# A change to a kernel

A Trainium2 kernel in Tile for eight cores. Each change is traced through the code before it is run; then its result is given, and at the end why.

## The reference

~~~python
import math
import jax, jax.numpy as jnp
from jax import lax
import numpy as np
D_MODEL = 1024
BATCH = 1
SEQ = 256
DEPTH = 2
N_EVEN = (DEPTH + 1) // 2
N_ODD = DEPTH // 2
D_FF = 2816
N_MOD = 9
EPS = 1e-6
ATT_HEADS = 4
ATT_QK_DIM = 64
ATT_V_DIM = 2 * ATT_QK_DIM
QK_COLS = ATT_HEADS * 2 * ATT_QK_DIM
ATT_WIDTH = ATT_HEADS * ATT_V_DIM
Q_BLOCK = 128
POOL_WINDOWS = (2, 4, 8, 16)
POOL_GROUPS = len(POOL_WINDOWS)
POOL_WIDTH = D_MODEL // 2
POOL_GROUP_DIM = POOL_WIDTH // POOL_GROUPS
AB_IN_WIDTH = 2 * QK_COLS + ATT_WIDTH + POOL_WIDTH
MIX_WIDTH = ATT_WIDTH + POOL_WIDTH
CONV_WIDTH = D_MODEL
CONV_K = 3
kernel_name = "hybrid_diffattn_pool_shortconv_macaron_adaln"
def rmsnorm(x, g):
    xf = x.astype(jnp.float32)
    y = xf * lax.rsqrt(jnp.mean(xf * xf, axis=-1, keepdims=True) + EPS)
    return (y * g.astype(jnp.float32)).astype(x.dtype)
def modulated_norm(x, g, shift, scale):
    return rmsnorm(x, g) * (1 + scale) + shift
def swiglu(h, wg, wu, wd):
    return (jax.nn.silu(h @ wg) * (h @ wu)) @ wd
def diff_attention(q1, q2, k1, k2, v, lam):
    b, h, s, _ = q1.shape
    nb = s // Q_BLOCK
    scale = ATT_QK_DIM ** -0.5
    kpos = jnp.arange(s)
    def blocks(q):
        return q.reshape(b, h, nb, Q_BLOCK, q.shape[-1]).transpose(2, 0, 1, 3, 4)
    def one_block(args):
        qa, qb, i = args
        qpos = i * Q_BLOCK + jnp.arange(Q_BLOCK)
        mask = kpos[None, :] <= qpos[:, None]
        def probs(q, k):
            sc = jnp.einsum('bhqd,bhkd->bhqk', q, k).astype(jnp.float32) * scale
            sc = jnp.where(mask, sc, -jnp.inf)
            return jax.nn.softmax(sc, axis=-1)
        w = probs(qa, k1) - lam * probs(qb, k2)
        return jnp.einsum('bhqk,bhkd->bhqd', w.astype(v.dtype), v)
    out = lax.map(one_block, (blocks(q1), blocks(q2), jnp.arange(nb)))
    return out.transpose(1, 2, 0, 3, 4).reshape(b, h, s, v.shape[-1])
def multiscale_pool(u, pool_w, pool_scale):
    b, s, _ = u.shape
    uf = u.astype(jnp.float32).reshape(b, s, POOL_GROUPS, POOL_GROUP_DIM)
    cs = jnp.cumsum(uf, axis=1)
    t = jnp.arange(s)
    outs = []
    for g, w in enumerate(POOL_WINDOWS):
        csg = cs[:, :, g]
        lagged = jnp.pad(csg, ((0, 0), (w, 0), (0, 0)))[:, :s]
        cnt = jnp.minimum(t + 1, w).astype(jnp.float32)[None, :, None]
        outs.append((csg - lagged) / cnt - uf[:, :, g])
    d = jnp.stack(outs, axis=2)
    y = jnp.einsum('bsgc,gcd->bsgd', d, pool_w.astype(jnp.float32))
    y = y.reshape(b, s, POOL_WIDTH) * pool_scale.astype(jnp.float32)
    return y.astype(u.dtype)
def attn_pool_mixer(h, layer_idx, w_in, qk_g, lq1, lk1, lq2, lk2, subln_g, pool_w, pool_scale, w_out):
    b, s, _ = h.shape
    proj = h @ w_in
    q, k, v, u = jnp.split(proj, [QK_COLS, 2 * QK_COLS, 2 * QK_COLS + ATT_WIDTH], axis=-1)
    q = rmsnorm(q.reshape(b, s, ATT_HEADS, 2, ATT_QK_DIM), qk_g[0]).transpose(0, 2, 3, 1, 4)
    k = rmsnorm(k.reshape(b, s, ATT_HEADS, 2, ATT_QK_DIM), qk_g[1]).transpose(0, 2, 3, 1, 4)
    v = v.reshape(b, s, ATT_HEADS, ATT_V_DIM).transpose(0, 2, 1, 3)
    lam_init = 0.8 - 0.6 * math.exp(-0.3 * layer_idx)
    f32 = jnp.float32
    lam = (jnp.exp(jnp.sum(lq1.astype(f32) * lk1.astype(f32)))
           - jnp.exp(jnp.sum(lq2.astype(f32) * lk2.astype(f32))) + lam_init)
    o = diff_attention(q[:, :, 0], q[:, :, 1], k[:, :, 0], k[:, :, 1], v, lam)
    o = rmsnorm(o, subln_g) * (1 - lam_init)
    o = o.transpose(0, 2, 1, 3).reshape(b, s, ATT_WIDTH)
    p = multiscale_pool(u, pool_w, pool_scale)
    return jnp.concatenate([o, p], axis=-1) @ w_out
def short_conv_mixer(h, w_in, conv_w, w_out):
    b_gate, c_gate, xin = jnp.split(h @ w_in, 3, axis=-1)
    v = c_gate * xin
    s = v.shape[1]
    vp = jnp.pad(v, ((0, 0), (CONV_K - 1, 0), (0, 0)))
    y = conv_w[0] * vp[:, 0:s]
    for j in range(1, CONV_K):
        y = y + conv_w[j] * vp[:, j:j + s]
    return (b_gate * y) @ w_out
def setup_float32(seed: int = 0) -> dict:
    key = jax.random.key(0)
    ks = jax.random.split(key, 24)
    f32 = jnp.float32
    def nrm(k, shape, scale):
        return jax.random.normal(k, shape, f32) * scale
    D = D_MODEL
    return {
        "x": nrm(ks[0], (BATCH, SEQ, D), 1.0),
        "c": nrm(ks[1], (BATCH, D), 1.0),
        "norm_g": 1.0 + nrm(ks[2], (DEPTH, 3, D), 0.05),
        "w_ada": nrm(ks[3], (DEPTH, D, N_MOD * D), D ** -0.5),
        "b_ada": nrm(ks[4], (DEPTH, N_MOD * D), 0.02),
        "ffn_wg": nrm(ks[5], (DEPTH, 2, D, D_FF), D ** -0.5),
        "ffn_wu": nrm(ks[6], (DEPTH, 2, D, D_FF), D ** -0.5),
        "ffn_wd": nrm(ks[7], (DEPTH, 2, D_FF, D), D_FF ** -0.5),
        "w_in_ab": nrm(ks[8], (N_EVEN, D, AB_IN_WIDTH), D ** -0.5),
        "qk_norm_g": 1.0 + nrm(ks[9], (N_EVEN, 2, ATT_QK_DIM), 0.05),
        "lambda_q1": nrm(ks[10], (N_EVEN, ATT_QK_DIM), 0.1),
        "lambda_k1": nrm(ks[11], (N_EVEN, ATT_QK_DIM), 0.1),
        "lambda_q2": nrm(ks[12], (N_EVEN, ATT_QK_DIM), 0.1),
        "lambda_k2": nrm(ks[13], (N_EVEN, ATT_QK_DIM), 0.1),
        "subln_g": 1.0 + nrm(ks[14], (N_EVEN, ATT_V_DIM), 0.05),
        "pool_w": nrm(ks[15], (N_EVEN, POOL_GROUPS, POOL_GROUP_DIM, POOL_GROUP_DIM), POOL_GROUP_DIM ** -0.5),
        "pool_scale": 1.0 + nrm(ks[16], (N_EVEN, POOL_WIDTH), 0.1),
        "w_out_ab": nrm(ks[17], (N_EVEN, MIX_WIDTH, D), MIX_WIDTH ** -0.5),
        "w_in_c": nrm(ks[18], (N_ODD, D, 3 * CONV_WIDTH), D ** -0.5),
        "conv_w": nrm(ks[19], (N_ODD, CONV_K, CONV_WIDTH), CONV_K ** -0.5),
        "w_out_c": nrm(ks[20], (N_ODD, CONV_WIDTH, D), CONV_WIDTH ** -0.5),
    }
def reference_float32(x, c, norm_g, w_ada, b_ada, ffn_wg, ffn_wu, ffn_wd, w_in_ab, qk_norm_g,
              lambda_q1, lambda_k1, lambda_q2, lambda_k2, subln_g, pool_w, pool_scale,
              w_out_ab, w_in_c, conv_w, w_out_c):
    b = x.shape[0]
    c_act = jax.nn.silu(c)
    for l in range(DEPTH):
        mod = (c_act @ w_ada[l] + b_ada[l]).reshape(b, N_MOD, 1, D_MODEL)
        sh1, sc1, g1, sh2, sc2, g2, sh3, sc3, g3 = [mod[:, i] for i in range(N_MOD)]
        h = modulated_norm(x, norm_g[l, 0], sh1, sc1)
        x = x + 0.5 * g1 * swiglu(h, ffn_wg[l, 0], ffn_wu[l, 0], ffn_wd[l, 0])
        h = modulated_norm(x, norm_g[l, 1], sh2, sc2)
        if l % 2 == 0:
            e = l // 2
            m = attn_pool_mixer(h, l, w_in_ab[e], qk_norm_g[e], lambda_q1[e], lambda_k1[e],
                                lambda_q2[e], lambda_k2[e], subln_g[e], pool_w[e],
                                pool_scale[e], w_out_ab[e])
        else:
            o = l // 2
            m = short_conv_mixer(h, w_in_c[o], conv_w[o], w_out_c[o])
        x = x + g2 * m
        h = modulated_norm(x, norm_g[l, 2], sh3, sc3)
        x = x + 0.5 * g3 * swiglu(h, ffn_wg[l, 1], ffn_wu[l, 1], ffn_wd[l, 1])
    return x
_drawn_inputs = setup_float32
def setup_float32(seed=0):
    import zlib
    import numpy as np
    out = dict(_drawn_inputs(seed))
    spreads = {}
    factors = {'qk_norm_g': 4.14, 'lambda_q1': 8.0, 'lambda_q2': 3.016, 'subln_g': 2.844}
    for name, (base, spread) in spreads.items():
        noise = np.random.default_rng([zlib.crc32(name.encode()), seed]).standard_normal(out[name].shape)
        drawn = base * np.exp(spread * noise) if base else spread * noise
        out[name] = __import__('jax').numpy.asarray(drawn.astype(out[name].dtype))
    for name, factor in factors.items():
        out[name] = (out[name] * factor).astype(out[name].dtype)
    return out
def setup_inputs():
    return {k: jnp.asarray(v).astype(jnp.bfloat16) for k, v in setup_float32(0).items()}
def reference(**inputs):
    out = reference_float32(**{k: v.astype(jnp.float32) for k, v in inputs.items()})
    return jax.tree.map(lambda v: v.astype(jnp.bfloat16), out)
~~~

## The kernel

This version passes the check below. Parts that the changes do not touch are left out, as marked.

~~~python
import math
import numpy as np
import ml_dtypes
import concourse.bass as bass
from concourse import mybir
BF = mybir.dt.bfloat16
F32 = mybir.dt.float32
ALU = mybir.AluOpType
AF = mybir.ActivationFunctionType
AX = mybir.AxisListType
GROUPS = [list(range(8))]
ALL = ("core_a", "core_b", "hbm")
EPS = 1e-6
LAM_INIT = 0.8 - 0.6 * math.exp(-0.3 * 0)
NEG = -1e30
ENG = mybir.EngineType
C_MASK, C_MSA, C_MSB, C_MPB, C_BLK, C_STK, C_END = 0, 256, 320, 384, 448, 576, 640
def _const_tables():
    tab = np.zeros((8, 128, C_END), np.float32)
    p = np.arange(128)[:, None]
    for pid in range(8):
        h, j = pid // 2, pid % 2
# ... lines 23 to 33 left out
        tab[pid, :, C_STK:C_STK + 64] = (p % 64) == i
    return tab.astype(ml_dtypes.bfloat16), np.eye(128).astype(ml_dtypes.bfloat16)
def input_shard_spec():
    return {
        "x": (None, None, ALL),
        "norm_g": (None, None, ALL),
# ... lines 40 to 48 left out
def kernel(tc, ins, outs):
# ... lines 50 to 54 left out
    with tc.sbuf_pool(name="wt", bufs=1) as W, tc.sbuf_pool(name="sb", bufs=2) as S, \
# ... lines 56 to 58 left out
        V, A, T, G = nc.vector, nc.scalar, nc.tensor, nc.gpsimd
# ... lines 60 to 62 left out
        bada = W.tile([18, 1024], BF, name="bada")
        pr1 = W.tile([32, 128], BF, name="pr1")
# ... lines 65 to 70 left out
        wa = [W.tile([128, 9216], BF, name=f"wa{l}") for l in range(2)]
        wg = {(l, f): W.tile([128, 8, 352], BF, name=f"wg{l}{f}") for l in range(2) for f in range(2)}
        wu = {(l, f): W.tile([128, 8, 352], BF, name=f"wu{l}{f}") for l in range(2) for f in range(2)}
        wd = {(l, f): W.tile([128, 3, 1024], BF, name=f"wd{l}{f}") for l in range(2) for f in range(2)}
        wqk = W.tile([128, 8, 2, 128], BF, name="wqk")
        wvu = W.tile([128, 8, 2, 128], BF, name="wvu")
        wpool = W.tile([128, 128], BF, name="wpool")
        woab = W.tile([128, 8, 128], BF, name="woab")
        wc = W.tile([128, 8, 3, 128], BF, name="wc")
        woc = W.tile([128, 8, 128], BF, name="woc")
        pieces = []
        def piece(us, out, in_, i=0):
            pieces.append((us, out, in_, i))
        def p_up(key, w, src):
            for q in range(4):
                piece(0.54, w[key][:, 2 * q:2 * q + 2, :],
                      ins[src][key[0], key[1], q * 256:q * 256 + 256].rearrange("(t p) n -> p t n", p=128))
        def p_dn(l, f):
            for k in range(3):
                rows = 128 if k < 2 else 96
                piece(0.78, wd[l, f][0:rows, k, :], ins["ffn_wd"][l, f, k * 128:k * 128 + rows])
        def p_ada(l, i0, i1):
            for i in range(i0, i1):
                piece(0.78, wa[l][:, i * 1024:i * 1024 + 1024],
                      ins["w_ada"][l, bass.ds(pid * 128, 128), i * 1024:i * 1024 + 1024], i)
# ... lines 96 to 100 left out
        def p_sq(dst, src):
            for q in range(2):
                piece(0.73, dst[:, 4 * q:4 * q + 4], src[:, 4 * q:4 * q + 4])
# ... lines 104 to 121 left out
        p_dn(1, 1)
        bank, last = [0.0], [None]
        def feed(us, ev=None):
            bank[0] += us
            last[0] = ev
            while pieces and bank[0] > 0.3:
                t, out, in_, _ = pieces.pop(0)
                d = ld(out=out, in_=in_)
                if ev is not None:
                    tc.add_manual_dep(d.ins, ev.ins.name, sync_dep, reason="load pacing")
                bank[0] -= t
        def need(*tiles):
            def waiting():
                return any(p_[1].tensor is t_[:].tensor or p_[1].tensor.name == t_[:].tensor.name
                           for p_ in pieces for t_ in tiles)
            while waiting():
                feed(max(0.0, 0.31 - bank[0]), last[0])
        ad = A.dma_start
        c8 = W.tile([128, 8], BF, name="c8")
        ad(out=c8[:], in_=ins["c"].rearrange("o (p t) -> p (o t)", t=8))
        xr = W.tile([128, 2, 128], BF, name="xr")
        ad(out=xr[:], in_=ins["x"][0].rearrange("(b p) f -> p b f", p=128))
        idt = W.tile([128, 128], BF, name="idt")
        ad(out=idt[:], in_=id_d[:])
        pr2 = W.tile([32, 128], BF, name="pr2")
        V.memset(pr2[:], 0.0)
        w0c = W.tile([128, 8, 2, 128], BF, name="w0c")
# ... lines 149 to 154 left out
        ccol = W.tile([128, 1], BF, name="ccol")
        tab = W.tile([128, C_END], BF, name="tab")
# ... lines 157 to 159 left out
        def start_chain(n, ev=None):
            while len(chain) < n:
                t, out, in_, _ = pieces.pop(0)
                d = ld(out=out, in_=in_)
                if len(chain) >= 5:
                    tc.add_manual_dep(d.ins, chain[-4].ins.name, sync_dep, reason="load pacing")
                elif ev is not None:
                    tc.add_manual_dep(d.ins, ev.ins.name, sync_dep, reason="load pacing")
                chain.append(d)
        start_chain(1)
        def load_pr2():
            gd(out=pr2[0:3, :], in_=ins["conv_w"][0])
            gd(out=pr2[3:4, :], in_=ins["pool_scale"][:, :])
            gd(out=pr2[4:5, :], in_=ins["subln_g"][:, :])
            for s in range(2):
                gd(out=pr2[5:7, s * 64:s * 64 + 64], in_=ins["qk_norm_g"][0])
            for i, n in enumerate(("lambda_q1", "lambda_k1", "lambda_q2", "lambda_k2")):
                gd(out=pr2[7 + i:8 + i, 0:64], in_=ins[n][:, :])
        ident = idt[:]
        blk = tab[:, C_BLK:C_BLK + 128]
        wide = W.tile([128, 512], BF, name="wide")
        V.memset(wide[:], 1.0)
        ones = wide[:, 0:128]
        def warm(dst, n):
            d = dst.rearrange("p a b -> p (a b)") if len(dst.shape) == 3 else dst
            for _ in range(n):
                mm(d, ones, wide[:, 0:d.shape[1]], start=True, stop=True)
        negh = W.tile([128, 1], F32, name="negh")
        V.memset(negh[:], -0.5)
        epst = W.tile([128, 1], F32, name="epst")
        V.memset(epst[:], EPS)
        early = W.tile([128, 64], BF, name="early")
# ... lines 192 to 194 left out
        vbuf = W.tile([128, 258], BF, name="vbuf")
        V.memset(vbuf[:, 0:2], 0.0)
        coef = W.tile([128, 1], F32, name="coef")
        V.memset(coef[:], 1.0)
        class Exchange:
            def __init__(self, stream, dsts):
                self.cm = tc.collective(replica_groups=GROUPS, shared_outs=dsts, sems=len(dsts), stream=stream)
                self.cc, self.i = self.cm.__enter__(), 0
            def send(self, dst, src, kind, pattern):
                r = self.cc.sems[self.i]
                self.i += 1
                inc = self.cc.remote_dma_broadcast_einops(dst, src, remote_sem=r, **{kind: pattern})
                self.cc.wait_inc(r, inc, acquire=[dst])
                if self.i == len(self.cc.sems):
                    self.cm.__exit__(None, None, None)
        ex = [None]
        def allgather(dst, src):
            ex[0].send(dst, src, "repeat", "R p f -> S p R f")
        def alltoall(dst, src):
            ex[0].send(dst, src, "rearrange", "R p S f -> S p R f")
        def split(dst_hl, src):
            V.tensor_copy(dst_hl[0], src)
            V.tensor_tensor(dst_hl[1], src, dst_hl[0], ALU.subtract)
        spin = PU.tile([128, 512], F32, tag="u", name="spin")
        warm(spin[:], 6)
        cf = W.tile([128, 9], F32, name="cf")
        A.activation(cf[:, 0:8], c8[:], AF.Silu)
        chl = W.tile([128, 9, 2], BF, name="chl")
        split((chl[:, 0:8, 0], chl[:, 0:8, 1]), cf[:, 0:8])
        par = W.tile([128, 64], F32, name="par")
        identf = W.tile([128, 128], F32, name="identf")
        pt_ps = PM.tile([128, 32], BF, tag="m")
        x32 = W.tile([128, 2, 128], F32, name="x32")
        xps = [PM.tile([128, 128], BF, tag="m", name="xp") for hb in range(2)]
        for hb in range(2):
# ... lines 230 to 232 left out
        modv = [W.tile([128, 9], F32, name=f"modv{l}") for l in range(2)]
        avec, gvec, shv = {}, {}, {}
        def derive(l, i0, i1, tmp):
            def v0():
                V.tensor_tensor(modv[l][:, i0:i1], tmp, par[:, l * 9 + i0:l * 9 + i1], ALU.add)
            def v1():
                for s in range(3):
                    if i0 <= 3 * s + 2 < i1:
                        g = gvec[l, s] = W.tile([128, 1], F32, name=f"g{l}{s}")
                        V.tensor_scalar(g[:], modv[l][:, 3 * s + 2:3 * s + 3], 1.0 if s == 1 else 0.5, None, ALU.mult)
            def v15():
                for s in range(3):
                    if i0 <= 3 * s + 1 < i1:
                        a = avec[l, s] = W.tile([128, 1], F32, name=f"a{l}{s}")
                        V.scalar_tensor_tensor(a[:], modv[l][:, 3 * s + 1:3 * s + 2], 1.0,
                                               par[:, 18 + l * 3 + s:19 + l * 3 + s], ALU.add, ALU.mult)
                for s in range(3):
                    if i0 <= 3 * s < i1:
                        v = shv[l, s] = W.tile([128, 2], BF, name=f"sh{l}{s}")
                        V.tensor_copy(v[:, 0:1], modv[l][:, 3 * s:3 * s + 1])
                return v2()
            def v2():
                for s in range(3):
                    if i0 <= 3 * s < i1:
                        v = shv[l, s]
                        return V.tensor_tensor(v[:, 1:2], modv[l][:, 3 * s:3 * s + 1], v[:, 0:1], ALU.subtract)
            return [v0, v1, v15]
        def mods_mm(l, i0, i1):
            n = i1 - i0
            while any(p_[1].tensor.name == wa[l][:].tensor.name and p_[3] < i1 for p_ in pieces):
                feed(max(0.0, 0.31 - bank[0]), last[0])
            ps = PM.tile([128, 8, n, 2], F32, tag="m", name="mods")
            for i in range(n):
                for m in range(8):
                    col = (i0 + i) * 1024 + m * 128
                    mm(ps[:, m, i, :], wa[l][:, col:col + 128], chl[:, 8, :], start=True, stop=True)
            return ps
        def mods_pack(ps, dst, n):
            f = S.tile([128, 8, n], F32, tag=f"msum{n}", bufs=1, name="msum")
            V.tensor_reduce(f[:], ps[:], AX.X, ALU.add)
            V.tensor_copy(dst[:, :, 0:n], f[:])
            return V.tensor_tensor(dst[:, :, n:2 * n], f[:], dst[:, :, 0:n], ALU.subtract)
        def mods_get(l, i0, i1, src):
            n = i1 - i0
            tmp = S.tile([128, n], F32, tag=f"mtmp{l}{i0}", bufs=1, name="mtmp")
            def v():
                V.tensor_reduce(tmp[:], src().rearrange("p s (z i) -> p i s z", z=2), AX.XY, ALU.add)
            return [v] + derive(l, i0, i1, tmp[:])
        ST = ("A", "B")
        class Half:
            pass
        nop = lambda: None
        hv = [Half(), Half()]
        for h_ in hv:
            h_.msg, h_.rn, h_.yq, h_.rqs, h_.fq = None, [], [], [], []
        def open_ex(stream, what):
            dsts = []
            for w in what.split():
# ... lines 291 to 295 left out
                if w[0] == "r":
                    h.rn.append((S.tile([128, 8, 136], BF, tag="rcv" + n, name="rcv" + n), 128 + int(w[2:] or 0)))
                    dsts.append(h.rn[-1][0][:, :, 0:h.rn[-1][1]])
                elif w[0] == "q":
                    h.rqs.append(S.tile([128, 8, 64], BF, tag=f"rcvq{len(h.rqs)}", bufs=1, name="rcvq"))
                    dsts.append(h.rqs[-1][:])
                elif w[0] == "g":
                    h.fq.append(S.tile([64, 8, 128], BF, tag=f"finq{len(h.fq)}", bufs=1, name="finq"))
                    dsts.append(h.fq[-1][:])
                elif w[0] == "y":
                    h.yq.append(S.tile([128, 8, 131], BF, tag="y" + n, name="y" + n))
                    dsts.append(h.yq[-1][:])
                else:
                    h.fin = S.tile([128, 8, 128], BF, tag="y" + n, name="fin" + n)
                    dsts.append(h.fin[:])
            ex[0] = Exchange(stream, dsts)
        def y_sq(hb):
            h = hv[hb]
            h.sq = S.tile([128, 128], BF, tag="sq", name="sq")
            A.activation(h.sq[:], x32[:, hb, :], AF.Square)
        def y_msg(hb, l, s, eng):
            h = hv[hb]
            if h.msg is None:
                h.msg = S.tile([128, 131], BF, tag=f"ymsg{hb}", name="ymsg")
            (G if eng is A else V).tensor_copy(h.msg[:, 128:130], shv[l, s][:])
            if eng is A:
                return A.activation(h.msg[:, 0:128], x32[:, hb, :], AF.Copy, scale=avec[l, s][:])
            return V.tensor_scalar(h.msg[:, 0:128], x32[:, hb, :], avec[l, s][:], None, ALU.mult)
        def y_sp(hb):
            h = hv[hb]
            if h.msg is None:
                h.msg = S.tile([128, 131], BF, tag=f"ymsg{hb}", name="ymsg")
            h.sp = PM.tile([128, 1], F32, tag="m", name="sp")
            mm(h.sp[:], h.sq[:], ones[:, 0:1], start=True, stop=True)
        def y_ss(hb):
            h = hv[hb]
            h.ssev = V.tensor_scalar(h.msg[:, 130:131], h.sp[:], 1.0 / 1024, EPS / 8, ALU.mult, ALU.add)
        def y_sum(hb):
            y_sp(hb)
            y_ss(hb)
        def y_send(hb, us=1.4):
            h = hv[hb]
            h.yn = h.yq.pop(0)
            allgather(h.yn[:], h.msg[:])
            h.msg = None
            feed(us, h.ssev)
        def norm(hb):
            h = hv[hb]
            h.y = h.yn
            ss = S.tile([128, 1], F32, tag="ss")
            V.tensor_reduce(ss[:], h.y[:, :, 130], AX.X, ALU.add)
            h.rc = S.tile([128, 1], F32, tag=f"rc{hb}")
            nc.gpsimd.tensor_tensor(h.rc[:], ss[:], negh[:], ALU.pow)
        def norm_bcast(hb):
            h = hv[hb]
            rp = PM.tile([128, 128], F32, tag="m")
            mm(rp[:], h.rc[:].broadcast_to([128, 128]), identf[:], start=True, stop=True)
            h.rb = S.tile([128, 128], F32, tag=f"rb{hb}")
            A.copy(h.rb[:], rp[:])
        def rb2(hb, rows, n):
            return hv[hb].rb[0:rows].rearrange("p (o f) -> p o f", o=1).broadcast_to([rows, n, 128])
        bias_t = {(l, f): W.tile([128, 3, 2], F32, name=f"bu{l}{f}") for l in range(2) for f in range(2)}
        def up_mm(l, f, hb, mt, gi, alone=False, mid=None):
            h = hv[hb]
            n = 130 if hb == 0 else 128
            rows = 128 if mt < 2 else 96
            if gi == 0:
                h.ps[mt] = PU.tile([128, 2, 132], F32, tag="u", name="ups")
            elif alone:
                h.ps[mt] = PM.tile([128, 2, 132], F32, tag="m", name="ups")
            w = (wg, wu)[gi][l, f]
            need(w)
            for k in range(8):
                if k == 4 and mid is not None:
                    mid()
                mm(h.ps[mt][0:rows, 0 if alone else gi, 0:n], w[:, k, mt * 128:mt * 128 + rows], h.y[:, k, 0:n],
                   start=k == 0, stop=k == 7)
        def up_t(l, f, hb, mt, gi=None):
            h = hv[hb]
            rows = 128 if mt < 2 else 96
            b = bias_t[l, f]
            if gi != 1:
                h.t[mt] = S.tile([128, 2, 128], BF, tag="t", bufs=3, name="t")
                h.sg[mt] = S.tile([128, 128], BF, tag="sg", bufs=3, name="sg")
            t, ps = h.t[mt], h.ps[mt]
            def silu():
                A.activation(h.sg[mt][0:rows], t[0:rows, 0, :], AF.Silu, bias=b[0:rows, mt, 0:1])
            if gi is None:
                if hb == 0:
                    V.tensor_reduce(b[0:rows, mt, :], ps[0:rows, :, 128:130], AX.X, ALU.add)
                V.tensor_tensor(t[0:rows], ps[0:rows, :, 0:128], rb2(hb, rows, 2), ALU.mult)
                silu()
            else:
                if hb == 0:
                    V.tensor_reduce(b[0:rows, mt, gi:gi + 1], ps[0:rows, 0, 128:130], AX.X, ALU.add)
                V.tensor_tensor(t[0:rows, gi, :], ps[0:rows, 0, 0:128], h.rb[0:rows], ALU.mult)
                if gi == 0:
                    silu()
        def up_act(l, f, hb, mt):
            h = hv[hb]
            rows = 128 if mt < 2 else 96
            V.scalar_tensor_tensor(h.act[0:rows, mt, :], h.t[mt][0:rows, 1, :], bias_t[l, f][0:rows, mt, 1:2],
                                   h.sg[mt][0:rows], ALU.add, ALU.mult)
        def down(l, f, hb, mods=None, ysum=lambda: None, ysend=lambda: None, nxt=None, us=2.8, late=lambda: None, mods_late=False, mp=None, y_late=False, nf=True):
            h = hv[hb]
            w = wd[l, f]
            need(w)
            n = 2 * (mods[2] - mods[1]) if mods else 0
            snd = S.tile([128, 8, 136], BF, tag=f"snd{hb}")
            dn = [PD.tile([128, 4, 128], F32, tag=f"d{q}", name=f"d{q}") for q in range(2)]
            if not y_late:
                ysum()
                ysend()
            if mods and not mods_late and mp is None:
                mp = mods_mm(*mods)
            for k in range(3):
                rows = 128 if k < 2 else 96
                for m in range(8):
                    if y_late and k == 1 and m == 4:
                        y_sp(1 - hb)
                    mm(dn[m // 4][:, m % 4, :], w[0:rows, k, m * 128:m * 128 + 128], h.act[0:rows, k, :],
                       start=k == 0 and m % 4 == 0, stop=k == 2, skip_group_check=True)
                if k == 1:
                    up_t(l, f, hb, 2, 1)
                    if y_late:
                        y_ss(1 - hb)
                        ysend()
                    up_act(l, f, hb, 2)
                    late()
                    if mods and not mods_late:
                        mods_pack(mp, snd[:, :, 128:128 + n], n // 2)
            if nxt is not None and nf:
                norm(nxt)
            V.tensor_copy(snd[:, 0:4, 0:128], dn[0][:])
            ev = A.copy(snd[:, 4:8, 0:128], dn[1][:])
            if nxt is not None and not nf:
                norm(nxt)
            def send():
                e = mods_pack(mods_mm(*mods), snd[:, :, 128:128 + n], n // 2) if mods_late else ev
                h.rcv, w_ = h.rn.pop(0)
                assert w_ == 128 + n
                alltoall(h.rcv[:, :, 0:128 + n], snd[:, :, 0:128 + n])
                feed(us, e)
            if mods_late:
                h.send = send
            else:
                send()
        def down_last(l, f, hb):
            h = hv[hb]
            w = wd[l, f]
            need(w)
            dn = [PD.tile([128, 8, 64], F32, tag=f"d{q}", name=f"d{q}") for q in range(2)]
            snd = [S.tile([128, 8, 64], BF, tag=f"sndq{q}", bufs=1, name="sndq") for q in range(2)]
            for k in range(3):
                rows = 128 if k < 2 else 96
                for c in range(2):
                    for m in range(8):
                        mm(dn[c][:, m, :], w[0:rows, k, m * 128:m * 128 + 128], h.act[0:rows, k, c * 64:c * 64 + 64],
                           start=k == 0 and m == 0, stop=k == 2, skip_group_check=True)
                if k == 1:
                    up_t(l, f, hb, 2, 1)
                    up_act(l, f, hb, 2)
            A.copy(snd[0][:], dn[0][:])
            alltoall(h.rqs[0][:], snd[0][:])
            V.tensor_copy(snd[1][:], dn[1][:])
            alltoall(h.rqs[1][:], snd[1][:])
        def final_half0(hb, c, n):
            hv[hb].fps = hv[hb].fps if c else []
            ps = fill("m", 128, n, "fps")[0:64]
            mm(ps, x32[:, hb, c * 64:c * 64 + 64], identf[:], start=True, stop=False)
            hv[hb].fps.append(ps)
        def final_half(hb, c):
            h = hv[hb]
            ps = h.fps[c]
            for r in range(8):
                mm(ps, h.rqs[c][:, r, :], dgl[:], start=False, stop=r == 7)
            msg = S.tile([64, 128], BF, tag=f"fmsg{c}", bufs=1, name="fmsg")
            V.tensor_copy(msg[:], ps)
            allgather(h.fq[c][:], msg[:])
        def out_half(hb, c):
            t0 = hb * 128 + c * 64
            ld(out=outs[0][0, t0:t0 + 64, :], in_=hv[hb].fq[c][:].rearrange("p r f -> p (r f)"))
        def update(l, s, hb, ps):
            V.scalar_tensor_tensor(x32[:, hb, :], ps, gvec[l, s][:], x32[:, hb, :], ALU.mult, ALU.add)
        def reduce(hb):
            h = hv[hb]
            h.ups = PM.tile([128, 512], F32, tag="m", name="rd")
            for r in range(8):
                mm(h.ups[:, 0:128], ident, h.rcv[:, r, 0:128], start=r == 0, stop=r == 7)
        def ffn_half(l, f, hb, red, upd, ym, ysum, ysend, opn, g_first=False, mods=None, get=(), hooks=(), nxt=None, us=2.8, late=lambda: None, red_late=False, nf=True, last=False):
            h = hv[hb]
            h.ps, h.t, h.sg = [None] * 3, [None] * 3, [None] * 3
            h.act = S.tile([128, 3, 128], BF, tag=f"act{hb}")
            hooks, get = list(hooks) + [nop] * 4, list(get) + [nop] * 5
            if g_first:
                norm(hb)
                y_msg(1, 0, 0, V)
                y_send(1, 0)
                opn()
                for mt in range(3):
                    up_mm(l, f, hb, mt, 0)
                norm_bcast(hb)
                hooks[0]()
                for mt in range(3):
                    if mt == 2:
                        up_t(l, f, hb, 2, 0)
                    up_mm(l, f, hb, mt, 1, mt == 2)
                    if mt < 2:
                        up_t(l, f, hb, mt)
                    if mt == 1:
                        up_act(l, f, hb, 0)
                up_act(l, f, hb, 1)
                down(l, f, hb, mods, nxt=nxt, us=us, mods_late=True)
                return
            if red_late:
                up_mm(l, f, hb, 0, 0, mid=hooks[0])
                up_mm(l, f, hb, 0, 1)
                hooks[1]()
                norm_bcast(hb)
                hooks[2]()
                up_mm(l, f, hb, 1, 0)
                up_mm(l, f, hb, 1, 1)
                up_t(l, f, hb, 0)
                up_t(l, f, hb, 1)
                up_act(l, f, hb, 0)
                up_mm(l, f, hb, 2, 0)
                up_t(l, f, hb, 2, 0)
                up_act(l, f, hb, 1)
                up_mm(l, f, hb, 2, 1, True)
                mp = mods_mm(*mods) if mods else None
                red()
                upd()
                ym()
                down(l, f, hb, mods, ysum, lambda: (ysend(), opn()), nxt, us, late, mp=mp, y_late=True, nf=nf)
                return
            up_mm(l, f, hb, 0, 0)
            hooks[0]()
            up_mm(l, f, hb, 0, 1)
            hooks[1]()
            norm_bcast(hb)
            hooks[3]()
            up_t(l, f, hb, 0)
            up_mm(l, f, hb, 1, 0)
            hooks[2]()
            up_mm(l, f, hb, 1, 1)
            for g in get[:3]:
                g()
            red()
            up_t(l, f, hb, 1)
            get[3]()
            upd()
            up_act(l, f, hb, 0)
            up_act(l, f, hb, 1)
            ym()
            up_mm(l, f, hb, 2, 0)
            up_t(l, f, hb, 2, 0)
            up_mm(l, f, hb, 2, 1, True)
            if last:
                down_last(l, f, hb)
                return
            down(l, f, hb, mods, ysum, lambda: (ysend(), opn()), nxt, us, late, nf=nf)
        kt = W.tile([128, 2, 128], F32, name="kt")
        vt = W.tile([128, 2, 2, 128], BF, name="vt")
        bqk = W.tile([128, 2], F32, name="bqk")
        bv = W.tile([128, 1], F32, name="bv")
        lam1 = W.tile([128, 1], F32, name="lam1")
        lps = W.tile([128, 2], F32, name="lps")
        le = W.tile([128, 2], F32, name="le")
        gg = W.tile([128, 1], F32, name="gg")
        gs = W.tile([128, 1], F32, name="gs")
        def mix_params1():
            p2 = PM.tile([128, 32], BF, tag="m")
            T.transpose(p2[:], pr2[:], ident[0:32, 0:32])
            V.tensor_copy(par[:, 32:64], p2[:])
            pl = S.tile([128, 2], BF, tag="lam", bufs=1)
            lv = par[:, 39:43].rearrange("p (a b) -> p a b", b=2)
            V.tensor_tensor(pl[:], lv[:, :, 0], lv[:, :, 1], ALU.mult)
            V.tensor_tensor(gg[:], par[:, 37:38], par[:, 38:39], ALU.mult)
            V.tensor_scalar(gs[:], par[:, 36:37], 1.0 - LAM_INIT, None, ALU.mult)
            return pl
        def mix_params1b(pl):
            lp = PM.tile([128, 2], F32, tag="m")
            mm(lp[:], ones, pl[:], start=True, stop=True)
            V.tensor_copy(lps[:], lp[:])
        def mix_params2():
            A.preload_act_table_set("natural_log_exp_and_others")
        def mix_params3():
            V.scalar_tensor_tensor(coef[64:128], le[64:128, 1:2], -LAM_INIT, le[64:128, 0:1], ALU.add, ALU.subtract)
            V.tensor_tensor(lam1[:], le[:, 1:2], le[:, 0:1], ALU.subtract)
            V.tensor_scalar(lam1[:], lam1[:], 1.0 - LAM_INIT, None, ALU.add)
        def rs_ln(ss_ps, n, cols, tag):
            lnv = S.tile([128, cols], F32, tag=f"ln{tag}", name="lnv")
            A.activation(lnv[:], ss_ps, AF.Ln, scale=1.0 / n, bias=epst[:])
            return lnv
        def rs_exp(lnv, cols, tag):
            r = S.tile([128, cols], F32, tag=f"rs{tag}", name="rsv")
            A.activation(r[:], lnv[:], AF.Exp, scale=-0.5)
            return r
        def ab_qk(hb, ci, k0=0, k1=8):
            h = hv[hb]
            n = 130 if hb == 0 else 128
            need(wqk, wvu, wpool, tab)
            if ci == 1 and k0 == 0:
                h.qk = PU.tile([128, 2, 132], F32, tag="u", name="qk")
            for k in range(k0, k1):
                mm(h.qk[:, ci, 0:n], wqk[:, k, ci, :], h.y[:, k, 0:n], start=k == 0, stop=k == 7)
        def ab_vu(hb, k0=0, k1=8):
            h = hv[hb]
            if k0 == 0:
                h.vu = PU.tile([128, 256], F32, tag="u", name="vu")
            for k in range(k0, k1):
                mm(h.vu[:], h.y[:, k, 0:128], wvu[:, k].rearrange("p c n -> p (c n)"), start=k == 0, stop=k == 7)
        def ab_bias_mm():
            h = hv[0]
            h.bps = PM.tile([128, 2], F32, tag="m", name="bps")
            for k in range(8):
                mm(h.bps[:], wvu[:, k, 0, :], h.y[:, k, 128:130], start=k == 0, stop=k == 7)
        def ab_bias():
            V.tensor_reduce(bv[:], hv[0].bps[:], AX.X, ALU.add)
            V.tensor_tensor(bv[:], bv[:], lam1[:], ALU.mult)
        def ab_t(hb, us=0):
            h = hv[hb]
            if hb == 0:
                V.tensor_reduce(bqk[:], h.qk[:, :, 128:130], AX.X, ALU.add)
            t = h.qt = S.tile([128, 2, 128], F32, tag="qkt", name="qkt")
            feed(us, V.tensor_tensor(t[:], h.qk[:, :, 0:128], rb2(hb, 128, 2), ALU.mult))
            h.sqk = S.tile([128, 192], BF, tag="sqk", name="sqk")
            h.tq = S.tile([128, 64], F32, tag="tq", name="tq")
            V.tensor_scalar(h.tq[:], t[:, 0, bass.ds(j64, 64)], bqk[:, 0:1], None, ALU.add)
        def ab_t2(hb):
            h = hv[hb]
            A.activation(h.sqk[:, 64:192], h.qt[:, 1, :], AF.Square, bias=bqk[:, 1:2])
            A.activation(h.sqk[:, 0:64], h.tq[:], AF.Square)
        def ab_rs(hb, n):
            h = hv[hb]
            sp = fill("m", 192, n, "spq")
            mm(sp, blk, h.sqk[:], start=True, stop=True)
            h.rq = rs_exp(rs_ln(sp, 64, 192, "qk"), 192, "qk")
        def ab_qkn(hb):
            h = hv[hb]
            h.qh = S.tile([128, 64], F32, tag="qh", name="qh")
            V.scalar_tensor_tensor(kt[:, hb, :], h.qt[:, 1, :], bqk[:, 1:2], h.rq[:, 64:192], ALU.add, ALU.mult)
            V.scalar_tensor_tensor(h.qh[:], h.tq[:], gg[:], h.rq[:, 0:64], ALU.mult, ALU.mult)
        def ab_v(hb):
            h = hv[hb]
            V.tensor_scalar(vt[:, hb].rearrange("p c n -> p (c n)"), h.vu[:], h.rc[:], None, ALU.mult)
        def ab_sc(hb, n=0):
            h = hv[hb]
            nk = (hb + 1) * 128
            h.sc = fill("m", nk, n, "sc")
            ktf = kt[:].rearrange("p b n -> p (b n)")
            for s in range(2):
                rr = slice(64 * s, 64 * s + 64)
                mm(h.sc[rr, :], h.qh[rr, :], ktf[rr, 0:nk], start=True, stop=True)
        def ab_sm(hb):
            h = hv[hb]
            nk = (hb + 1) * 128
            sm = S.tile([128, nk], F32, tag=f"sm{hb}", name="sm")
            nmx = S.tile([128, 1], F32, tag="nmx", name="nmx")
            ev = V.tensor_tensor_reduce(sm[:], h.sc, tab[:, C_MASK + 256 - nk:C_MASK + 256], -0.125, 3e38,
                                        ALU.add, ALU.min, nmx[:])
            feed((1.4, 0)[hb], ev)
            h.pe = S.tile([128, nk], F32, tag=f"pe{hb}", name="pe")
            h.den = S.tile([128, 1], F32, tag=f"den{hb}", name="den")
            A.activation(h.pe[:], sm[:], AF.Exp, bias=nmx[:], scale=-1.0, accum_out=h.den[:])
        def ab_cm(hb):
            h = hv[hb]
            rd = S.tile([128, 1], F32, tag="rd", name="rden")
            V.reciprocal(rd[:], h.den[:])
            h.cm = S.tile([128, 64], F32, tag="cm", name="cm")
            V.tensor_scalar(h.cm[:], tab[:, C_STK:C_STK + 64], rd[:], coef[:], ALU.mult, ALU.mult)
        def ab_pool1(hb, n=0):
            h = hv[hb]
            h.omsg = S.tile([128, 128], BF, tag=f"omsg{hb}", name="omsg")
            h.dp = fill("m", 64, n, "dp")
            if hb == 0:
                mm(h.dp, vt[:, 0, 1, :], tab[:, C_MSA:C_MSA + 64], start=True, stop=True)
            else:
                mm(h.dp, vt[:, 0, 1, :], tab[:, C_MPB:C_MPB + 64], start=True, stop=False)
                mm(h.dp, vt[:, 1, 1, :], tab[:, C_MSB:C_MSB + 64], start=False, stop=True)
        def ab_pool2(hb):
            h = hv[hb]
            h.ds = S.tile([128, 64], BF, tag="ds", name="ds")
            V.tensor_copy(h.ds[:], h.dp)
        def ab_pool3(hb):
            h = hv[hb]
            h.pp = PM.tile([128, 64], F32, tag="m", name="pp")
            mm(h.pp[:], wpool[:], h.ds[:], start=True, stop=True)
        def ab_pool4(hb):
            h = hv[hb]
            V.tensor_scalar(h.omsg[:, 64:128], h.pp[:], par[:, 35:36], None, ALU.mult)
        def ab_wp(hb, n):
            h = hv[hb]
            wp = fill("m", 128, n, "wp").rearrange("p (a b) -> p a b", b=64)
            for b in range(hb + 1):
                mm(wp[:, b, :], h.pe[:, b * 128:b * 128 + 128], h.cm[:], start=True, stop=True)
            h.wt = S.tile([128, 2, 64], BF, tag="wt", name="wt")
            V.tensor_copy(h.wt[:, 0:hb + 1, :], wp[:, 0:hb + 1, :])
        def ab_op(hb):
            h = hv[hb]
            op = PM.tile([128, 64], F32, tag="m", name="op")
            for b in range(hb + 1):
                mm(op[:], vt[:, b, 0, :], h.wt[:, b, :], start=b == 0, stop=b == hb)
            h.so = S.tile([128, 64], BF, tag="so", name="so")
            A.activation(h.so[:], op[:], AF.Square, bias=bv[:])
            h.og = S.tile([128, 64], F32, tag="og", name="og")
            V.tensor_scalar(h.og[:], op[:], bv[:], gs[:], ALU.add, ALU.mult)
        def ab_sp2(hb):
            h = hv[hb]
            sp2 = PM.tile([128, 64], F32, tag="m", name="sp2")
            mm(sp2[:], ones, h.so[:], start=True, stop=True)
            h.ro = rs_exp(rs_ln(sp2[:], 128, 64, "o"), 64, "o")
        def ab_omsg(hb, us):
            h = hv[hb]
            ev = V.tensor_tensor(h.omsg[:, 0:64], h.og[:], h.ro[:], ALU.mult)
            h.rcv = h.rn.pop(0)[0]
            allgather(h.rcv[:, :, 0:128], h.omsg[:])
            feed(us, ev)
        def ab_out2(hb):
            h = hv[hb]
            need(woab)
            h.ups = PM.tile([128, 512], F32, tag="m", name="rd")
            for k in range(8):
                part, hd = k // 4, k % 4
                mm(h.ups[:, 0:128], woab[:, k, :], h.rcv[:, 2 * hd:2 * hd + 2, part * 64:part * 64 + 64],
                   start=k == 0, stop=k == 7)
        bc = W.tile([128, 3], F32, name="bc")
        dcw = W.tile([128, 3, 128], BF, name="dcw")
        def c_params():
            for jj in range(3):
                V.tensor_scalar(dcw[:, jj, :], ident, par[:, 32 + jj:33 + jj], None, ALU.mult)
        def c_proj(hb, mid=nop):
# ... lines 728 to 731 left out
            for gi, grp in enumerate(((1, 2), (0,))):
                ps = PU.tile([128, 2, 132], F32, tag="u", name="cps")
                h.cps.append(ps)
                for q, ci in enumerate(grp):
# ... lines 736 to 739 left out
                    if q == 0:
                        mid()
                        mid = nop
        def c_t(hb, gi):
            h = hv[hb]
            ps, g0, ng = ((h.cps[0], 1, 2), (h.cps[1], 0, 1))[gi]
            if gi == 0:
                h.ct = S.tile([128, 3, 128], F32, tag="ct", name="ct")
            if hb == 0:
                V.tensor_reduce(bc[:, g0:g0 + ng], ps[:, 0:ng, 128:130], AX.X, ALU.add)
            V.tensor_tensor(h.ct[:, g0:g0 + ng, :], ps[:, 0:ng, 0:128], rb2(hb, 128, ng), ALU.mult)
            if gi == 0:
                h.xi = S.tile([128, 128], F32, tag="cxi", name="cxi")
                V.tensor_scalar(h.xi[:], h.ct[:, 2, :], bc[:, 2:3], None, ALU.add)
        def c_v(hb):
            h = hv[hb]
            o = 2 + hb * 128
            V.scalar_tensor_tensor(vbuf[:, o:o + 128], h.ct[:, 1, :], bc[:, 1:2], h.xi[:], ALU.add, ALU.mult)
        def c_conv(hb):
            h = hv[hb]
            h.cv = PM.tile([128, 128], F32, tag="m", name="cv")
            o = hb * 128
            for jj in range(3):
                mm(h.cv[:], dcw[:, jj, :], vbuf[:, o + jj:o + jj + 128], start=jj == 0, stop=jj == 2)
        def c_omsg(hb):
            h = hv[hb]
            h.omsg = S.tile([128, 128], BF, tag=f"omsg{hb}", name="omsg")
            ev = V.scalar_tensor_tensor(h.omsg[:], h.ct[:, 0, :], bc[:, 0:1], h.cv[:], ALU.add, ALU.mult)
            h.rcv = h.rn.pop(0)[0]
            allgather(h.rcv[:, :, 0:128], h.omsg[:])
            feed((0, 2.5)[hb], ev)
        def c_out(hb):
            h = hv[hb]
            h.ups = PM.tile([128, 512], F32, tag="m", name="rd")
            if hb == 0:
                warm(h.ups[:], 2)
            for k in range(8):
                need(woc)
                mm(h.ups[:, 0:128], woc[:, k, :], h.rcv[:, k, 0:128], start=k == 0, stop=k == 7)
        dgl = W.tile([128, 128], BF, name="dgl")
        def final(hb, n):
            h = hv[hb]
            ps = fill("m", 128, n, "fps")
            mm(ps, x32[:, hb, :], identf[:], start=True, stop=False)
            for r in range(8):
                mm(ps, h.rcv[:, r, 0:128], dgl[:], start=False, stop=r == 7)
            msg = S.tile([128, 128], BF, tag=f"omsg{hb}")
            V.tensor_copy(msg[:], ps)
            allgather(h.fin[:], msg[:])
        class steps:
            def __init__(self, l, s, hb, mm_=reduce, eng=A, us=1.4):
                nl, ns = (l, s + 1) if s < 2 else (l + 1, 0)
                self.red = lambda: mm_(hb)
                def upd():
                    update(l, s, hb, hv[hb].ups[:, 0:128])
                    y_sq(hb)
                self.upd = upd
                self.ym = lambda: y_msg(hb, nl, ns, eng)
                self.ysum = lambda: y_sum(hb)
                self.ysend = lambda: y_send(hb, us)
            def all(self):
                return self.red, self.upd, self.ym, self.ysum, self.ysend
        def rget(l, i0, i1, hb):
            h = hv[hb]
            return mods_get(l, i0, i1, lambda: h.rcv[:, :, 128:128 + 2 * (i1 - i0)])
        mrcv = S.tile([128, 8, 8], BF, tag="mrcv", bufs=1)
        msnd = S.tile([128, 8, 8], BF, tag="msnd", bufs=1)
        def OE(stream, what):
            return lambda: open_ex(stream, what)
        def fill(tag, cols, n, name):
            t = PM.tile([128, 512], F32, tag=tag, name=name)
            warm(t[:], n)
            return t[:, 0:cols]
        open_ex("P", "yA yB")
        m0 = PU.tile([128, 2, 2], F32, tag="u")
        for hb in range(2):
# ... lines 816 to 818 left out
        for hb in range(2):
# ... lines 820 to 827 left out
        ms0 = S.tile([128, 2], F32, tag="ms0", bufs=1)
# ... lines 829 to 834 left out
        def h00():
            A.activation(cf[:, 8:9], ccol[:], AF.Silu)
            split((chl[:, 8:9, 0], chl[:, 8:9, 1]), cf[:, 8:9])
        warm(spin[:], 12)
        ffn_half(0, 0, 0, nop, nop, nop, nop, nop, OE("Q", "rA6 yA"), g_first=True, mods=(0, 2, 5), nxt=1, us=2.9, hooks=(h00,))
        pl_ = []
        def h01():
            hv[0].send()
            pl_.append(mix_params1())
        def h02():
            mix_params1b(pl_[0])
        ffn_half(0, 0, 1, *steps(0, 0, 0, us=1.6).all(), OE("P", "rB yB rA m yA"), get=rget(0, 2, 5, 0), nxt=0, us=2.8, hooks=(h01, nop, h02), late=mix_params2)
        A.activation(le[:], lps[:], AF.Exp)
        ab_qk(0, 1)
# ... lines 849 to 858 left out
        sB.red()
        sB.upd()
        sB.ym()
        y_sp(1)
        ab_qkn(0)
        y_ss(1)
        y_send(1, 2.8)
        ab_bias()
# ... lines 867 to 892 left out
        ab_qkn(1)
        gA = mods_get(0, 5, 9, lambda: mrcv[:])
        for v in gA[:3]:
            v()
# ... lines 897 to 899 left out
        ab_sc(1)
        sA.upd()
        gA[3]()
        sA.ym()
        ab_sm(1)
        ab_pool1(1)
        y_sp(0)
        y_ss(0)
        fill("m", 128, 3, "hold")
        y_send(0, 4.2)
# ... lines 910 to 917 left out
        def h0():
            ab_op(1)
        def h1():
            ab_sp2(1)
            ab_omsg(1, 3.4)
        def h2():
            A.preload_act_table_set("silu_and_others")
        ffn_half(0, 1, 0, *steps(0, 1, 1, ab_out2, us=0.6).all(), OE("P", "rA6 yA"), mods=(1, 0, 3), hooks=(h0, h1, h2), nxt=1, red_late=True, nf=False)
        ffn_half(0, 1, 1, *steps(0, 2, 0).all(), OE("Q", "rB yB"), get=rget(1, 0, 3, 0), nxt=0)
        ffn_half(1, 0, 0, *steps(0, 2, 1).all(), OE("P", "rA4 yA"), mods=(1, 3, 5), nxt=1)
        ffn_half(1, 0, 1, *steps(1, 0, 0).all(), OE("Q", "rB8 rA yB yA"), mods=(1, 5, 9), get=rget(1, 3, 5, 0), nxt=0, us=2.0)
        c_proj(0)
        c_params()
# ... lines 931 to 937 left out
        c_omsg(0)
        sB.upd()
        sB.ym()
        fill("m", 128, 3, "hold")
        sB.ysum()
        y_send(1, 1.6)
        for v in gB:
# ... lines 945 to 947 left out
        sA.red()
        sA.upd()
        norm(1)
        sA.ym()
        c_proj(1, lambda: (sA.ysum(), y_send(0, 2.0)))
        open_ex("P", "rB yB")
        c_t(1, 0)
# ... lines 955 to 957 left out
        def c1():
            c_conv(1)
            c_omsg(1)
        ffn_half(1, 1, 0, *steps(1, 1, 1, c_out).all(), OE("Q", "rA qB qB fA gB gB"), nxt=1, hooks=(c1,))
        ffn_half(1, 1, 1, nop, nop, nop, nop, nop, nop, last=True)
        for c in range(2):
            final_half0(1, c, 0)
# ... lines 965 to 972 left out
~~~

## The check

Each version is built for the chip and then run in the instruction-level simulator with its race detector on. The run must end, and the outputs must be finite and agree with the reference within bounds. A version can fail by a data race, a semaphore race, a deadlock, NaN or inf, wrong values, a read of memory that it has not written, or a refusal by the build. The simulator fills memory that was never written with NaN and refuses most reads of bytes that still belong to an earlier tile. Tile gives a tile its slot at its first write; tiles of one tag take their slots in the order in which the code first writes them, while other ready work may be reordered; a deadlock over slots is found when the kernel is built.

## Change 1, to the kernel above

~~~diff
--- before.py
+++ after.py
@@ -538,22 +538,29 @@
             up_mm(l, f, hb, 1, 0)
             hooks[2]()
             up_mm(l, f, hb, 1, 1)
+            if last:
+                up_t(l, f, hb, 1)
+                up_act(l, f, hb, 0)
+                up_mm(l, f, hb, 2, 0)
+                up_t(l, f, hb, 2, 0)
+                up_act(l, f, hb, 1)
+                up_mm(l, f, hb, 2, 1, True)
+                down_last(l, f, hb)
+                return
             for g in get[:3]:
                 g()
             red()
             up_t(l, f, hb, 1)
+            upd()
             get[3]()
-            upd()
             up_act(l, f, hb, 0)
-            up_act(l, f, hb, 1)
             ym()
             up_mm(l, f, hb, 2, 0)
+            up_mm(l, f, hb, 2, 1, True, mid=lambda: y_sp(1 - hb))
+            y_ss(1 - hb)
+            up_act(l, f, hb, 1)
             up_t(l, f, hb, 2, 0)
-            up_mm(l, f, hb, 2, 1, True)
-            if last:
-                down_last(l, f, hb)
-                return
-            down(l, f, hb, mods, ysum, lambda: (ysend(), opn()), nxt, us, late, nf=nf)
+            down(l, f, hb, mods, nop, lambda: (ysend(), opn()), nxt, us, late, nf=nf)
         kt = W.tile([128, 2, 128], F32, name="kt")
         vt = W.tile([128, 2, 2, 128], BF, name="vt")
         bqk = W.tile([128, 2], F32, name="bqk")
~~~

### Trace

1. The hunks, in order.
 - A `last` branch now returns before the `get`/`red` block. It calls `up_t`, `up_act`, `up_mm` and `down_last`, touching `h.ps`, `h.t`, `h.sg`, `h.act`, and tags "u", "m", "t", "sg".
 - `upd()` now precedes `get[3]()`: `x32`, `gvec`, `avec`, `shv`.
 - `up_act(l, f, hb, 1)` moves after `y_ss`.
 - `up_mm(l, f, hb, 2, 1, True, ...)` moves ahead of `up_t(l, f, hb, 2, 0)` and gets a `mid` that calls `y_sp(1 - hb)`: `h.ps[2]`, one "m" tile for `sp`.
 - `y_ss(1 - hb)` is issued here, and `down` receives `nop` for `ysum`.

2. The `last` branch serves `ffn_half(1, 1, 1, ...)`, where `red`, `upd`, `ym` are `nop` and `get` is empty, so skipping them loses nothing. Its order is `up_t` 1, `up_act` 0, `up_mm(2,0)`, `up_t(2,0)`, `up_act` 1, `up_mm(2,1,True)`. `up_t(2,0)` reads `h.ps[2]` while it is still the "u" tile set by `h.ps[mt] = PU.tile(...)`. `down_last` then runs `up_t(..., 2, 1)` on the "m" tile. This branch is sound.

3. Does `upd` before `get[3]` read a vector not yet made? For `ffn_half(0, 0, 1)`, `rget(0, 2, 5, 0)` gives [v, v0, v1, v15]. `get[:3]` runs v, v0, v1; v1 makes `gvec[0, 0]` from index 2. `update(0, 0, 0, ...)` needs exactly `gvec[0, 0]`. v15 makes `avec[0, 1]` and `shv[0, 1]`, read only by `ym()`, which still follows `get[3]()`. Closed.

4. Does `1 - hb` name the half that `ysum` named? Calls on this path: (0,0,1) with steps half 0; (0,1,1) half 0; (1,0,0) half 1; (1,0,1) half 0; (1,1,0) half 1. All match. `h.sq` is written in `upd` by `y_sq`, and `h.msg` exists after `ym()`. `y_ss` writes column 130 before `ysend` inside `down`, so the message is complete and `h.ssev` is set.

5. Does the `sp` matmul in the middle of the k loop disturb the accumulation of `ps[2]`? After k = 0..3 into the "m" tile, `mid()` issues a `start=True` matmul into another "m" tile. The Trainium skill's PSUM page says such a matmul clears bits only in its own bank and quadrants, and PSUM tiles are padded to a bank, so two live tiles do not share one. k = 4..7 then accumulates correctly. First writes of "m" remain `rd`, `ups`, `sp`, then `mods`, the earlier order. `rd` is freed by `update`, whose inputs precede on the PE queue. The `sp` matmul waits on the Square from `upd`, which waits only on that earlier work. No cycle shows.

6. What does `up_t(l, f, hb, 2, 0)` now read? First trip, (0,0,1), hb = 1, rows = 96, n = 128:
 - `up_mm(..., 2, 0)`: `gi == 0`, so `h.ps[2] = PU.tile([128, 2, 132], ...)`; `wg` products go to index 0.
 - `up_mm(..., 2, 1, True)`: `elif alone: h.ps[mt] = PM.tile(...)`. The name `h.ps[2]` is rebound. `wu` products go to index 0, since `0 if alone else gi` is 0.
 - `up_t(..., 2, 0)`: `t, ps = h.t[mt], h.ps[mt]` takes the PM tile. `t[0:96, 0, :]` becomes up × rb, and `silu()` acts on it.
 - in `down`, `up_t(..., 2, 1)` reads the same PM tile into `t[:, 1, :]`.
 The gate tile in "u" is written and never read.

7. Could it be hidden or turn into NaN? All columns read are written: 128 for hb = 1, and 130 for hb = 0, where `128:130` is reduced too. So the values are finite. The tracked read waits on the `wu` matmuls, so no access is unordered. `up_act(..., 2)` multiplies silu(up + gate bias) by (up + bias) instead of silu(gate) by it. For hb = 0 in (1,0,0) and (1,1,0), `b[..., 2, 0]` also becomes the up bias, and for (1,0,1) the bias comes from that corrupted (1,0,0) tile.

8. Size: 96 of this core's 352 hidden rows, on every core, in five half-FFNs. `wg` and `wu` are independent random matrices, so over a quarter of the hidden contributions are unrelated to the reference. They enter the residual through `gvec`, far above bf16 rounding.

9. `up_act(l, f, hb, 1)` only moves later; it reads `h.t[1]`, `h.sg[1]`, and "t" and "sg" have three buffers for three row tiles, so the three do not wait for one another's slots. It still precedes `down`'s k = 1 matmuls.

10. Weighing: the only certain fault is the rebound `h.ps[2]`, met on every schedule and silent at build. Memory, slots and ordering close in what is printed. The forecast is finite but wrong outputs.

Verdict before the run: it gives wrong values (chance of passing: 3 in 100).

### Result

The version gave wrong values.

~~~text
AssertionError: relative error 5.519143e-01 > 2e-2
assert 0.5519143312131893 < 0.02
~~~

## Trying a fix

Step 6 found it: `up_mm(l, f, hb, 2, 1, True, ...)` rebinds `h.ps[2]` before `up_t(l, f, hb, 2, 0)`. Step 8's wrong rows give the relative error 0.5519 against 0.02. A repair can read the gate tile before the rebinding; moving that one call suffices.

~~~diff
--- before.py
+++ after.py
@@ -557,8 +557,8 @@
             ym()
             up_mm(l, f, hb, 2, 0)
+            up_t(l, f, hb, 2, 0)
             up_mm(l, f, hb, 2, 1, True, mid=lambda: y_sp(1 - hb))
             y_ss(1 - hb)
             up_act(l, f, hb, 1)
-            up_t(l, f, hb, 2, 0)
             down(l, f, hb, mods, nop, lambda: (ysend(), opn()), nxt, us, late, nf=nf)
         kt = W.tile([128, 2, 128], F32, name="kt")
~~~

The gate tile is again read while `h.ps[2]` names it, as the `g_first`, `red_late` and `last` paths do. The first writes of tag "m" keep the order `rd`, `ups`, `sp`, `mods`, and no tile is added. The early `sp` waits only on the Square that `upd` issued. What remains is an ordering or slot fault that moving the call could bring; none shows in the printed lines. Chance of passing: 93 in 100.

The patched version passed the check.

The run confirms that calling `up_t(l, f, hb, 2, 0)` before the rebinding is enough; the patched version was not run on a chip. The patch cures the fault and gives up only the late place of that call: the `mid` matmul, the early `y_ss` and the `last` branch stay. "The early `sp` waits only on the Square" is too narrow: it also needs a free slot of tag "m". The pass does not test any of the kept hunks by itself.

## Why change 1 failed

The deciding rule comes from the code: `t, ps = h.t[mt], h.ps[mt]` binds when `up_t` is called, so the tile read is the one that the attribute names at that moment. Before the change, the order of the two calls protected the gate tile. The emitted instructions are themselves wrong in the failing version, so a chip would compute wrong values too (not run).

The trace in hindsight. The forecast was right and the cause is the real one; step 6 decided it.

Step 8 is false in "in five half-FFNs": six are wrong. `bias_t[1, 1]` is written only for `hb == 0`, in (1, 1, 0), where index 0 of row tile 2 takes the up bias, and (1, 1, 1) reads it in `silu()`. Step 2's "This branch is sound" holds for the branch's own code, which the patched version keeps; what step 2 does not see is that the gate bias it reads was made wrong in (1, 1, 0).

The share of 96 in 352 recounts correctly. The patched version keeps the `last` branch, `upd()` before `get[3]()`, the `mid` call and the later `up_act(l, f, hb, 1)`. Its pass bears out steps 3, 4, 5 and 9 in the simulator, for these lines taken together. Step 5's claim that no cycle shows, and step 10's that the slots close in what is printed, also depend on the buffer count of the pool `PM`, which stands in left-out lines; both versions were built and ran as far as the comparison, so no slot deadlock arose.

To carry over. When calls that pass a tile through a mutable attribute such as `h.ps[mt]` are reordered, check which tile the attribute names at each reader's call, and follow any cached result such as `bias_t` into later calls that only read it.
